# Dilated-attention phase: PE issue order of the first score steps, and the rotary sine work on VectorE spread over two slots per projection unit

A Trainium2 kernel in raw Bass, reviewed for correctness before it was run.

## The reference

~~~python
import jax, jax.numpy as jnp
from jax import lax
import numpy as np
import math
D_MODEL = 1024
BATCH = 1
SEQ = 1024
DEPTH = 1
D_MIX = D_MODEL
D_POOL = D_MIX // 2
POOL_WINDOWS = (2, 4, 8, 16)
N_POOL_GROUPS = len(POOL_WINDOWS)
POOL_GROUP = D_POOL // N_POOL_GROUPS
HEAD_DIM = 64
D_ATTN = D_MIX - D_POOL
N_HEADS = D_ATTN // HEAD_DIM
N_KV_HEADS = 2
GQA_GROUP = N_HEADS // N_KV_HEADS
D_KV = N_KV_HEADS * HEAD_DIM
WINDOW = 128
BLOCK = 128
IN_WIDTHS = (D_POOL, D_POOL, D_ATTN, D_KV, D_KV, D_ATTN)
D_IN = sum(IN_WIDTHS)
EPS = 1e-6
NEG_INF = -1e30
def rmsnorm(x, gain):
    x32 = x.astype(jnp.float32)
    y = x32 * lax.rsqrt(jnp.mean(x32 * x32, axis=-1, keepdims=True) + EPS) * gain.astype(jnp.float32)
    return y.astype(x.dtype)
def alibi_slopes():
    return jnp.exp2(-8.0 * jnp.arange(1, N_HEADS + 1, dtype=jnp.float32) / N_HEADS)
def pool_mixer(u, w_grp, scale):
    B, S, _ = u.shape
    u32 = u.astype(jnp.float32).reshape(B, S, N_POOL_GROUPS, POOL_GROUP)
    csum = jnp.cumsum(u32, axis=1)
    csum = jnp.concatenate([jnp.zeros_like(csum[:, :1]), csum], axis=1)
    pos = jnp.arange(1, S + 1, dtype=jnp.float32)
    means = []
    for g, w in enumerate(POOL_WINDOWS):
        c = csum[:, :, g]
        lo = jnp.concatenate([jnp.zeros_like(c[:, :w - 1]), c[:, :S + 1 - w]], axis=1)
        count = jnp.minimum(pos, float(w))[None, :, None]
        means.append((c[:, 1:] - lo) / count)
    pooled = jnp.stack(means, axis=2) - u32
    mixed = jnp.einsum('bsgc,gcd->bsgd', pooled.astype(u.dtype), w_grp)
    return mixed.reshape(B, S, D_POOL) * scale
def swa_sink_attention(q, k, v, sinks):
    B, S, _ = q.shape
    NB = S // BLOCK
    q = q.reshape(B, NB, BLOCK, N_KV_HEADS, GQA_GROUP, HEAD_DIM)
    k = k.reshape(B, NB, BLOCK, N_KV_HEADS, HEAD_DIM)
    v = v.reshape(B, NB, BLOCK, N_KV_HEADS, HEAD_DIM)
    def with_prev(t):
        prev = jnp.concatenate([jnp.zeros_like(t[:, :1]), t[:, :-1]], axis=1)
        return jnp.concatenate([prev, t], axis=2)
    kb, vb = with_prev(k), with_prev(v)
    scores = jnp.einsum('bnqhgd,bnkhd->bnhgqk', q, kb).astype(jnp.float32) * (HEAD_DIM ** -0.5)
    qi = jnp.arange(BLOCK)[:, None]
    kj = jnp.arange(2 * BLOCK)[None, :]
    dist = qi + BLOCK - kj
    in_win = (dist >= 0) & (dist < WINDOW)
    key_exists = (jnp.arange(NB)[:, None, None] > 0) | (kj >= BLOCK)[None]
    valid = in_win[None] & key_exists
    slopes = alibi_slopes().reshape(N_KV_HEADS, GQA_GROUP)
    bias = -slopes[:, :, None, None] * dist.astype(jnp.float32)
    scores = jnp.where(valid[None, :, None, None], scores + bias, NEG_INF)
    sink = jnp.broadcast_to(sinks.astype(jnp.float32).reshape(N_KV_HEADS, GQA_GROUP, 1, 1),
                            scores.shape[:-1] + (1,))
    probs = jax.nn.softmax(jnp.concatenate([scores, sink], axis=-1), axis=-1)[..., :-1]
    out = jnp.einsum('bnhgqk,bnkhd->bnqhgd', probs.astype(v.dtype), vb)
    return out.reshape(B, S, D_ATTN)
def first_inputs(seed: int = 0) -> dict:
    key = jax.random.key(seed)
    ks = jax.random.split(key, 9)
    x = jax.random.normal(ks[0], (BATCH, SEQ, D_MODEL), jnp.float32)
    w_in = jax.random.normal(ks[1], (DEPTH, D_MODEL, D_IN), jnp.float32) * D_MODEL ** -0.5
    pool_w = jax.random.normal(ks[2], (DEPTH, N_POOL_GROUPS, POOL_GROUP, POOL_GROUP), jnp.float32) * POOL_GROUP ** -0.5
    pool_scale = 1.0 + 0.1 * jax.random.normal(ks[3], (DEPTH, D_POOL), jnp.float32)
    attn_sinks = 0.5 * jax.random.normal(ks[4], (DEPTH, N_HEADS), jnp.float32)
    w_out = jax.random.normal(ks[5], (DEPTH, D_MIX, D_MODEL), jnp.float32) * D_MIX ** -0.5
    norm_pre = 1.0 + 0.1 * jax.random.normal(ks[6], (DEPTH, D_MODEL), jnp.float32)
    norm_post = 1.0 + 0.1 * jax.random.normal(ks[7], (DEPTH, D_MODEL), jnp.float32)
    return {"x": x, "w_in": w_in, "pool_w": pool_w, "pool_scale": pool_scale,
            "attn_sinks": attn_sinks, "w_out": w_out, "norm_pre": norm_pre, "norm_post": norm_post}
def first_block(x, w_in, pool_w, pool_scale, attn_sinks, w_out, norm_pre, norm_post):
    splits = [int(s) for s in np.cumsum(IN_WIDTHS)[:-1]]
    for layer in range(DEPTH):
        h = rmsnorm(x, norm_pre[layer])
        proj = h @ w_in[layer]
        pool_u, pool_gate, q, k, v, attn_gate = jnp.split(proj, splits, axis=-1)
        pool_out = pool_mixer(pool_u, pool_w[layer], pool_scale[layer]) * jax.nn.silu(pool_gate)
        attn_out = swa_sink_attention(q, k, v, attn_sinks[layer]) * jax.nn.silu(attn_gate)
        y = jnp.concatenate([pool_out, attn_out], axis=-1) @ w_out[layer]
        x = x + rmsnorm(y, norm_post[layer])
    return x
ROPE_THETA = 10000.0
RMS_EPS = 1e-6
NEG_INF_2 = -1e30
MLA_HEADS = 8
MLA_Q_RANK = 256
MLA_KV_RANK = 128
MLA_NOPE_DIM = 64
MLA_ROPE_DIM = 32
MLA_V_DIM = 64
MLA_QK_DIM = MLA_NOPE_DIM + MLA_ROPE_DIM
MLA_WIDTH = MLA_HEADS * MLA_V_DIM
Q_BLOCK = 128
DIL_CONFIGS = ((128, 1), (512, 4), (2048, 16))
DIL_GROUPS = len(DIL_CONFIGS)
DIL_HEADS_PER_GROUP = 8
DIL_HEAD_DIM = 64
DIL_HEADS = DIL_GROUPS * DIL_HEADS_PER_GROUP
DIL_QKV_WIDTH = DIL_HEADS * DIL_HEAD_DIM
DIL_WIDTH = DIL_HEADS_PER_GROUP * DIL_HEAD_DIM
IN_SPLITS = (MLA_Q_RANK, MLA_KV_RANK, MLA_ROPE_DIM, MLA_WIDTH,
             DIL_QKV_WIDTH, DIL_QKV_WIDTH, DIL_QKV_WIDTH, DIL_WIDTH,
             D_MODEL, D_MODEL)
IN_WIDTH = sum(IN_SPLITS)
def rmsnorm_2(x, g):
    xf = x.astype(jnp.float32)
    xf = xf * lax.rsqrt(jnp.mean(xf * xf, axis=-1, keepdims=True) + RMS_EPS)
    return xf.astype(x.dtype) * g
def rope(t, positions):
    dim = t.shape[-1]
    inv_freq = ROPE_THETA ** (-jnp.arange(0, dim, 2, dtype=jnp.float32) / dim)
    ang = positions.astype(jnp.float32)[..., None] * inv_freq
    ang = jnp.concatenate([ang, ang], axis=-1)[:, :, None, :]
    cos, sin = jnp.cos(ang).astype(t.dtype), jnp.sin(ang).astype(t.dtype)
    t1, t2 = t[..., : dim // 2], t[..., dim // 2:]
    rot = jnp.concatenate([-t2, t1], axis=-1)
    return t * cos + rot * sin
def mla_attention(c_q, c_kv, k_rope, positions, q_norm_g, kv_norm_g, w_uq, w_ukv):
    B, S, _ = c_q.shape
    q = (rmsnorm_2(c_q, q_norm_g) @ w_uq).reshape(B, S, MLA_HEADS, MLA_QK_DIM)
    q = jnp.concatenate([q[..., :MLA_NOPE_DIM], rope(q[..., MLA_NOPE_DIM:], positions)], axis=-1)
    q = q * (MLA_QK_DIM ** -0.5)
    kv = (rmsnorm_2(c_kv, kv_norm_g) @ w_ukv).reshape(B, S, MLA_HEADS, MLA_NOPE_DIM + MLA_V_DIM)
    k_nope, v = kv[..., :MLA_NOPE_DIM], kv[..., MLA_NOPE_DIM:]
    k_pe = rope(k_rope[:, :, None, :], positions)
    k = jnp.concatenate([k_nope, jnp.broadcast_to(k_pe, (B, S, MLA_HEADS, MLA_ROPE_DIM))], axis=-1)
    n_blk = S // Q_BLOCK
    qb = q.reshape(B, n_blk, Q_BLOCK, MLA_HEADS, MLA_QK_DIM).transpose(1, 0, 2, 3, 4)
    def one_block(q_blk):
        s = jnp.einsum('bqhd,bkhd->bhqk', q_blk, k).astype(jnp.float32)
        p = jax.nn.softmax(s, axis=-1).astype(v.dtype)
        return jnp.einsum('bhqk,bkhd->bqhd', p, v)
    out = lax.map(one_block, qb)
    return out.transpose(1, 0, 2, 3, 4).reshape(B, S, MLA_WIDTH)
def dilated_group(q, k, v, dilation, side):
    B, S, H, D = q.shape
    L = S // dilation
    nb = -(-L // side)
    Lp = nb * side
    def to_sub(t):
        t = t.reshape(B, L, dilation, H, D).transpose(0, 2, 3, 1, 4)
        return jnp.pad(t, ((0, 0), (0, 0), (0, 0), (0, Lp - L), (0, 0)))
    def neighbourhood(t):
        tp = jnp.pad(t, ((0, 0), (0, 0), (0, 0), (side, side), (0, 0)))
        tb = tp.reshape(B, dilation, H, nb + 2, side, D)
        return jnp.concatenate([tb[:, :, :, :-2], tb[:, :, :, 1:-1], tb[:, :, :, 2:]], axis=4)
    qb = to_sub(q).reshape(B, dilation, H, nb, side, D)
    kb = neighbourhood(to_sub(k))
    vb = neighbourhood(to_sub(v))
    a = jnp.arange(side)[:, None]
    c = jnp.arange(3 * side)[None, :]
    key_pos = (jnp.arange(nb)[:, None, None] - 1) * side + c[None]
    valid = (c >= a)[None] & (c <= a + 2 * side)[None] & (key_pos >= 0) & (key_pos < L)
    s = jnp.einsum('brhnqd,brhnkd->brhnqk', qb, kb).astype(jnp.float32) * (D ** -0.5)
    s = jnp.where(valid, s, NEG_INF_2)
    m = jnp.max(s, axis=-1, keepdims=True)
    p = jnp.exp(s - m)
    den = jnp.sum(p, axis=-1)
    o = jnp.einsum('brhnqk,brhnkd->brhnqd', p.astype(v.dtype), vb).astype(jnp.float32) / den[..., None]
    lse = m[..., 0] + jnp.log(den)
    o = o.reshape(B, dilation, H, Lp, D)[:, :, :, :L].transpose(0, 3, 1, 2, 4).reshape(B, S, H, D)
    lse = lse.reshape(B, dilation, H, Lp)[:, :, :, :L].transpose(0, 3, 1, 2).reshape(B, S, H)
    return o, lse
def dilated_mixture(q, k, v, positions):
    B, S, _ = q.shape
    q = rope(q.reshape(B, S, DIL_HEADS, DIL_HEAD_DIM), positions)
    k = rope(k.reshape(B, S, DIL_HEADS, DIL_HEAD_DIM), positions)
    v = v.reshape(B, S, DIL_HEADS, DIL_HEAD_DIM)
    outs, lses = [], []
    for g, (window, dilation) in enumerate(DIL_CONFIGS):
        sl = slice(g * DIL_HEADS_PER_GROUP, (g + 1) * DIL_HEADS_PER_GROUP)
        o, lse = dilated_group(q[:, :, sl], k[:, :, sl], v[:, :, sl], dilation, window // (2 * dilation))
        outs.append(o)
        lses.append(lse)
    outs = jnp.stack(outs, axis=0)
    alpha = jax.nn.softmax(jnp.stack(lses, axis=0), axis=0)
    out = jnp.sum(alpha[..., None] * outs, axis=0)
    return out.reshape(B, S, DIL_WIDTH).astype(q.dtype)
def hybrid_layer(x, positions, attn_norm_g, w_in, b_gate, mla_q_norm_g, mla_kv_norm_g,
                 w_uq, w_ukv, w_o_mla, w_o_dil, w_out):
    h = rmsnorm_2(x, attn_norm_g)
    proj = h @ w_in
    split_points = [int(p) for p in np.cumsum(IN_SPLITS)[:-1]]
    (c_q, c_kv, k_rope, z_mla, q_dil, k_dil, v_dil, z_dil,
     g_mla, g_dil) = jnp.split(proj, split_points, axis=-1)
    a_out = mla_attention(c_q, c_kv, k_rope, positions, mla_q_norm_g, mla_kv_norm_g, w_uq, w_ukv)
    y_mla = (a_out * jax.nn.silu(z_mla)) @ w_o_mla
    d_out = dilated_mixture(q_dil, k_dil, v_dil, positions)
    y_dil = (d_out * jax.nn.silu(z_dil)) @ w_o_dil
    gate_mla = jax.nn.sigmoid(g_mla + b_gate[:D_MODEL])
    gate_dil = jax.nn.sigmoid(g_dil + b_gate[D_MODEL:])
    merged = gate_mla * y_mla + gate_dil * y_dil
    return x + merged @ w_out
def second_inputs(seed: int = 0) -> dict:
    key = jax.random.key(seed)
    ks = jax.random.split(key, 14)
    f32 = jnp.float32
    def normal(k, shape, fan_in):
        return jax.random.normal(k, shape, f32) * fan_in ** -0.5
    def gain(k, shape):
        return 1.0 + 0.02 * jax.random.normal(k, shape, f32)
    x = jax.random.normal(ks[0], (BATCH, SEQ, D_MODEL), f32)
    positions = jnp.broadcast_to(jnp.arange(SEQ, dtype=jnp.int32)[None, :], (BATCH, SEQ))
    return {
        "x": x,
        "positions": positions,
        "attn_norm_g": gain(ks[1], (DEPTH, D_MODEL)),
        "w_in": normal(ks[2], (DEPTH, D_MODEL, IN_WIDTH), D_MODEL),
        "b_gate": 0.02 * jax.random.normal(ks[3], (DEPTH, 2 * D_MODEL), f32),
        "mla_q_norm_g": gain(ks[4], (DEPTH, MLA_Q_RANK)),
        "mla_kv_norm_g": gain(ks[5], (DEPTH, MLA_KV_RANK)),
        "w_uq": normal(ks[6], (DEPTH, MLA_Q_RANK, MLA_HEADS * MLA_QK_DIM), MLA_Q_RANK),
        "w_ukv": normal(ks[7], (DEPTH, MLA_KV_RANK, MLA_HEADS * (MLA_NOPE_DIM + MLA_V_DIM)), MLA_KV_RANK),
        "w_o_mla": normal(ks[8], (DEPTH, MLA_WIDTH, D_MODEL), MLA_WIDTH),
        "w_o_dil": normal(ks[9], (DEPTH, DIL_WIDTH, D_MODEL), DIL_WIDTH),
        "w_out": normal(ks[10], (DEPTH, D_MODEL, D_MODEL), D_MODEL),
        "final_norm_g": gain(ks[11], (D_MODEL,)),
    }
def second_block(x, positions, attn_norm_g, w_in, b_gate, mla_q_norm_g, mla_kv_norm_g,
              w_uq, w_ukv, w_o_mla, w_o_dil, w_out, final_norm_g):
    h = x
    for layer in range(DEPTH):
        h = hybrid_layer(h, positions, attn_norm_g[layer], w_in[layer], b_gate[layer],
                         mla_q_norm_g[layer], mla_kv_norm_g[layer], w_uq[layer], w_ukv[layer],
                         w_o_mla[layer], w_o_dil[layer], w_out[layer])
    return rmsnorm_2(h, final_norm_g)
def setup_inputs(seed=0):
    out = dict(first_inputs(seed))
    for name, value in second_inputs(seed + 1).items():
        if name != "x":
            out[name + "_2"] = value
    return out
def reference(
    x, w_in, pool_w, pool_scale, attn_sinks, w_out, norm_pre, norm_post, positions_2,
    attn_norm_g_2, w_in_2, b_gate_2, mla_q_norm_g_2, mla_kv_norm_g_2, w_uq_2, w_ukv_2,
    w_o_mla_2, w_o_dil_2, w_out_2, final_norm_g_2,
):
    x = first_block(
        x, w_in, pool_w, pool_scale, attn_sinks, w_out, norm_pre, norm_post,
    )
    return second_block(
        x, positions_2, attn_norm_g_2, w_in_2, b_gate_2, mla_q_norm_g_2, mla_kv_norm_g_2,
        w_uq_2, w_ukv_2, w_o_mla_2, w_o_dil_2, w_out_2, final_norm_g_2,
    )
_drawn_inputs = setup_inputs
def setup_inputs(seed=0):
    import zlib
    import numpy as np
    out = dict(_drawn_inputs(seed))
    spreads = {}
    factors = {'attn_sinks': 6.001,
     'attn_norm_g_2': 8.0,
     'b_gate_2': 8.0,
     'mla_q_norm_g_2': 8.0,
     'mla_kv_norm_g_2': 8.0,
     'w_uq_2': 2.814,
     'final_norm_g_2': 2.667}
    for name, (base, spread) in spreads.items():
        noise = np.random.default_rng([zlib.crc32(name.encode()), seed]).standard_normal(out[name].shape)
        drawn = base * np.exp(spread * noise) if base else spread * noise
        out[name] = __import__('jax').numpy.asarray(drawn.astype(out[name].dtype))
    for name, factor in factors.items():
        out[name] = (out[name] * factor).astype(out[name].dtype)
    return out
~~~

## The kernel before

This version passed the check below.

Parts that the change does not touch are left out, as marked.

~~~python
from contextlib import ExitStack
import concourse.bass as bass
import numpy as np
from concourse import mybir
F32 = mybir.dt.float32
F32R = mybir.dt.float32r
I32 = mybir.dt.int32
ALU = mybir.AluOpType
ACT = mybir.ActivationFunctionType
AX_X = mybir.AxisListType.X
P = 128
S = 1024
D = 1024
KT = D // P
TT = S // P
COLS = 512
HALF = S // COLS
EPS = 1e-6
NEG = -1e30
BIG = 3e38
H1 = 8
HD = 64
POOL_W = (2, 4, 8, 16)
PAD = 16
G = 4
HH = H1 // G
MASK_W = 3 * P
FREQS = 32
MLA_R = 32
MLA_QK = 96
C_Q, C_KV = 256, 128
C_W = C_Q + C_KV + MLA_R
DIL_QKV = 1536
DILATIONS = (1, 4, 16)
STAT = 2 * H1
SLOTS = 4
Q_SCALE = float(MLA_QK) ** -0.5
CHUNK_K = 2
STAGE = 2
TWO_PI = 6.283185307179586
TWO_PI_PARTS = (6.28125, 0.0019350051879882812, 3.019915981956752e-07)
PI_IN = 3.1415925
ROUND = 12582912.0
# ... lines 44 to 46 left out
def constants():
    q = np.arange(P)[:, None]
    c = np.arange(2 * P)[None, :]
    dist = (q + P - c).astype(np.float32)
    slopes = np.exp2(-8.0 * np.arange(1, H1 + 1, dtype=np.float32) / H1).astype(np.float32)
    valid = (dist >= 0) & (dist < P)
    swa = np.where(valid[:, None, :], -slopes[None, :, None] * dist[:, None, :], np.float32(NEG))
    swa = swa[:, [swa_head(i) for i in range(H1)]]
    j = np.arange(MASK_W)[None, :]
    band = np.where(np.abs(j - P - q) <= HD, 0.0, NEG)
    k = np.arange(P)[None, :]
    pairs = np.where(q % 2 == k % 2, 0.0, NEG)
    n = np.arange(PAD)
# ... lines 60 to 62 left out
    return {
        "c_swa": np.ascontiguousarray(swa.reshape(P, -1), np.float32),
        "c_mask": np.ascontiguousarray(np.concatenate([band, pairs], 1), np.float32),
        "c_inv": np.ascontiguousarray(inv, np.float32),
        "c_freq": np.ascontiguousarray(np.concatenate([f32, f16])[None, :], np.float32),
        "c_ident": np.eye(P, dtype=np.float32),
    }
def hybrid_blocks_kernel(nc, x, w_in, pool_w, pool_scale, attn_sinks, w_out, norm_pre, norm_post,
# ... lines 71 to 108 left out
    def sem(name):
        name = alias.get(name, (name, 0))[0]
        if name not in sems:
            sems[name] = ctx.enter_context(nc.semaphore(name))
# ... lines 113 to 156 left out
    x1_d = nc.dram_tensor("x1_scr", [S, D], F32, kind="Internal").ap()
    pool_d = nc.dram_tensor("pool_scr", [512, S], F32, kind="Internal").ap()
    zm_d = nc.dram_tensor("zm_scr", [512, S], F32, kind="Internal").ap()
    zd_d = nc.dram_tensor("zd_scr", [512, S], F32, kind="Internal").ap()
    g_d = nc.dram_tensor("gate_scr", [2 * D, S], F32, kind="Internal").ap()
    qn_d = nc.dram_tensor("q_nope_scr", [2, H1 * HD, S], F32, kind="Internal").ap()
    kn_d = nc.dram_tensor("k_nope_scr", [2, H1 * HD, S], F32, kind="Internal").ap()
    qr_d = nc.dram_tensor("q_rope_scr", [2, 2, P, S], F32, kind="Internal").ap()
    kr_d = nc.dram_tensor("k_rope_scr", [2, MLA_R, S], F32, kind="Internal").ap()
    v_d = nc.dram_tensor("v_mla_scr", [S, 2 * H1 * HD], F32, kind="Internal").ap()
    am_d = nc.dram_tensor("amla_scr", [512, S], F32, kind="Internal").ap()
    dd_d = nc.dram_tensor("dilout_scr", [512, S], F32, kind="Internal").ap()
    vd_d = nc.dram_tensor("v_dil_scr", [S, 512], F32, kind="Internal").ap()
    dil_d = [nc.dram_tensor(f"dil{g}_scr", [S, 512], F32, kind="Internal").ap() for g in range(3)]
    st_d = [nc.dram_tensor(f"dil_stat{g}_scr", [S, STAT], F32, kind="Internal").ap() for g in range(2)]
    def sb(name, shape, dt=F32, scope=ctx):
        return scope.enter_context(nc.sbuf_tensor(name, shape, dt))
    ps = ctx.enter_context(nc.psum_tensor("ps", [P, 8, COLS], F32))
# ... lines 175 to 179 left out
    EPS_C = small[:, 87:88]
# ... lines 181 to 240 left out
    cosT = sb("cos_table_T", [P, S], F32, tab)
    sinT = sb("sin_table_T", [P, S], F32, tab)
    s5 = ExitStack()
    cos_d = sb("cos_dil", [P, TT, FREQS], F32, s5)
# ... lines 245 to 270 left out
    ts = sb("values_out", [P, COLS], F32, s8)
    rot = sb("rope_swapped", [P, 1, COLS], F32, s8)
    osb = sb("dil_out", [P, 2, G, HD], F32, s8)
    dstat = sb("dil_stats_out", [P, 2, TT, STAT], F32, s8)
# ... lines 275 to 340 left out
    Y_BANKS = (6, 0, 2, 4)
    POOL_AT = (2, 4, 6, 8, 12, 13, 14, 15)
    FILL = (("agate", 0), ("q", 1), ("agate", 1))
    JOINT_LAG, JOINT_STEP = 7, 2
    LAST_JOINT = 16 + JOINT_LAG + JOINT_STEP * (TT - 1) + 2
    GATES = (("zm", "zd"), ("gm0", "gm1", "gd0", "gd1"))
    C_KINDS = ((0, P), (P, P), (C_Q, P), (C_Q + C_KV, MLA_R))
    PREP = ([("c", n, kind) for n in range(HALF) for kind in range(3)] + [("c", n, 3) for n in range(HALF)]
# ... lines 349 to 353 left out
    N_PREP = len(PREP) - 2 * HALF
    PREP_AT = {4: range(0, 3), 5: range(3, 6), 6: range(6, 8), 7: range(8, 22), 8: range(22, 24),
# ... lines 356 to 373 left out
    def window(g, t):
        if g == 2:
            return P * t, P, MASK_W, [(0, P, t, 0, P)]
        if g == 1:
            first = t - t % 2
            return P * first, 2 * P, P * (1 - t % 2), [(0, P, first, 0, P), (P, P, first + 1, 0, P)]
        if t in (0, TT - 1):
            first = S - 3 * HD if t else 0
            return first, 3 * HD, HD if t else P, [(0, P, t, 0, P), (HD, P, t + 1, HD, HD)]
        return P * t - HD, 2 * P, HD, [(0, P, t, 0, P), (P, P, t + 1, 0, P)]
    n_t = H1 * TT
    m_sum = ssq
    DIL_AT = 40
    OM_AT = 1
    D_UNITS = [(g, kind, t) for g in range(3) for kind in "kvq" for t in range(TT)]
    N_D = len(D_UNITS)
# ... lines 390 to 410 left out
    STEP_LAG = 4
    step_at = {}
    for u_, (g_, kind_, t_) in enumerate(D_UNITS):
        if kind_ == "q" and (g_ < 2 or t_ % 2):
            n_steps_ = 2 if g_ < 2 else 4
            for i_ in range(n_steps_):
                step_at[2 * u_ + STEP_LAG + i_] = g_, (2 * t_ if g_ < 2 else 4 * (t_ // 2)) + i_
    D_GATES = 4
    D_SLOTS = 2 * (N_D + D_GATES)
    def unit_before(slot):
        u = slot // 2 - 1
        if slot % 2 or not 0 <= u < N_D:
            return None
        return (u, rope_units(u), *D_UNITS[u])
    def d_bank(u):
        return (u - N_D) % 3
    def gate_bank(u):
# ... lines 428 to 437 left out
    ENG = ("pe", "act", "dve")
# ... lines 439 to 459 left out
    def _(sp):
        def head_load(h):
            Q, K = (x_[:].bitcast(F32) for x_ in (heads_q[h % 2], heads_k[h % 2]))
            nope, rope = slice(HD * h, HD * h + HD), slice(16 * h, 16 * h + 16)
            moves = [(Q[0:HD, 0, :], qn_d[0, nope]), (Q[0:HD, 1, :], qn_d[1, nope])]
            moves += [(Q[HD + 32 * copy + 16 * a:HD + 32 * copy + 16 * a + 16, part, :], qr_d[part, a, rope])
                      for copy, part in ((0, 0), (1, 0), (0, 1)) for a in range(2)]
            moves += [(K[0:HD, part, :], kn_d[part, nope]) for part in range(2)]
# ... lines 468 to 473 left out
        def values_load():
            rows = v_d.rearrange("(t p) c -> p t c", p=P)
            for half in range(2):
                ts = slice(4 * half, 4 * half + 4)
                sp.dma_start(V2[:, ts].rearrange("p t h a c -> p t (h a c)").bitcast(F32), rows[:, ts, :]).then_inc(sem("v_in"), 16)
        for t in (1, 3):
            sp.dma_start(xt[:, t, :], x_tok[t]).then_inc(sem(f"x_in{t}"), 16)
# ... lines 481 to 483 left out
        flat = [chunk for chunks in panels for chunk in chunks]
        def load_chunks(first, end):
            for n in range(first, end):
                load_chunk(n)
        def values_out(u):
            g, _, t = D_UNITS[u]
            sp.wait_ge(*after("d_read", u + 1))
            if g and t == 0:
                sp.wait_ge(*after("v_moved", 16 * (9, 17)[g - 1]))
# ... lines 493 to 554 left out
        for slot in range(D_SLOTS):
            u = slot // 2
            if slot % 2 == 0 and u in panel_start:
                place, start = slot, panel_start[u]
            done = unit_before(slot)
            if done and done[3] == "v":
                values_out(done[0])
            if slot - 2 in step_at:
                g, i = step_at[slot - 2]
                d_store(g, i)
                if i == 15 and g < 2:
# ... lines 566 to 570 left out
    def _(pool):
# ... lines 572 to 579 left out
        def split_high(n, parts):
            pool.wait_ge(*after(f"w_landed{n % STAGE}", 16 * (n // STAGE + 1)))
            for raw_, hi_, _ in parts:
                last = nc.gpsimd.tensor_scalar(hi_, raw_, 1.0, 0.0, ALU.mult, ALU.add)
            last.then_inc(sem("w_high"), 1)
        def split_low(n, parts, end=True):
            pool.wait_ge(*after("w_high", n + 1))
            for raw_, hi_, lo_ in parts:
                last = nc.gpsimd.tensor_tensor(lo_, raw_, hi_.bitcast(F32), ALU.subtract)
            if end:
                last.then_inc(sem("w_split"), 1)
        def m_gate(b):
            pool.wait_ge(*after("m_added", b + 1))
# ... lines 593 to 666 left out
    def _(pe):
# ... lines 668 to 673 left out
        def three_passes(acc, pairs):
            m = None
            for i, (ah, al, bh, bl) in enumerate(pairs):
                for j, (a, b) in enumerate(((ah, bh), (ah, bl), (al, bh))):
# ... lines 678 to 797 left out
        def swa_scores(i):
# ... lines 799 to 804 left out
            for j in (0, 2, 1, 3):
                h = swa_head(G * hh + j)
                rows = slice(HD * (h // 4), HD * (h // 4) + HD)
                m = pe.matmul(ps[:, j // 2, (j % 2) * 256:(j % 2) * 256 + nk], qT[rows, h % 4, P * t:P * t + P],
                              kT[rows, k0:k0 + nk], start=True, stop=True)
            m.then_inc(sem("swa_scored"), 1)
        def swa_transposes(i):
# ... lines 812 to 913 left out
        def gate_part(u, part):
# ... lines 915 to 917 left out
            if part == 0:
                if u % 8 == 0:
                    panel_ready(name)
                if u not in (19, 20):
                    unit_bank(4, u, "g_evac")
            for k in range(KT // 2 * part, KT // 2 * (part + 1)):
# ... lines 924 to 982 left out
        def d_proj(slot):
# ... lines 984 to 986 left out
            s = index[name] % 2
            bank = ps[:, d_bank(u), :]
            if part == 0:
                if t == 0:
                    panel_ready(name)
                if u >= 3:
                    pe.wait_ge(*after("d_read", u - 2))
            j, n = divmod(t, 2)
            for k in range(KT // 2 * part, KT // 2 * (part + 1)):
# ... lines 996 to 1001 left out
                    m = pe.matmul(bank, a, b, start=(k == 0 and i == 0), stop=(k == KT - 1 and i == 2))
            if part == 1:
                m.then_inc(sem("d_done"), 1)
        def d_scores(g, i):
            n = d_step(g, i)
            j, tiles = step_of(g, i)
            if i % (4 if g == 2 else 2) == 0:
                q_unit = i // 2 if g < 2 else i // 2 + 1
                pe.wait_ge(*after("roped", 16 * g + 8 + q_unit + 1))
            if n >= 1:
                pe.wait_ge(*after("d_max", n))
            for b, t in enumerate(tiles):
                k0, nk, _, _ = window(g, t)
                for a in range(2):
                    rows = slice(HD * a, HD * a + HD)
                    m = pe.matmul(ps[:, 3 + a, 256 * b:256 * b + nk], qTd[rows, j % 2, P * t:P * t + P],
                                  kTd[rows, j, k0:k0 + nk], start=True, stop=True)
            m.then_inc(sem("d_scored"), 1)
        def d_transposes(g, i):
            n = d_step(g, i)
            pe.wait_ge(*after("d_exp", G * (n + 1)))
            if n >= 1:
                pe.wait_ge(*after("d_pT", n))
            c = 0
            for b, t in enumerate(step_of(g, i)[1]):
                for a in range(2):
                    for c0, width, _, _, _ in window(g, t)[3]:
                        m = pe.transpose(ps[:, 5 + c // 4, (c % 4) * P:(c % 4) * P + P],
                                         prd[n % 2][:, 2 * b + a, c0:c0 + width], ident[:])
                        c += 1
            m.then_inc(sem("d_T"), 1)
        def d_values(g, i):
            n = d_step(g, i)
            j, tiles = step_of(g, i)
            if i == 0:
                pe.wait_ge(*after("v_moved", 16 * (9 + 8 * g)))
            pe.wait_ge(*after("d_pT", n + 1))
            if n >= 1:
                pe.wait_ge(*after("d_out", n))
            c = 0
            for b, t in enumerate(tiles):
                blocks = window(g, t)[3]
                for a in range(2):
                    h, o = 2 * j + a, HD * (2 * b + a)
                    for kb, (_, _, vt, r0, nr) in enumerate(blocks):
                        m = pe.matmul(ps[:, 7, o:o + HD], pTd[r0:r0 + nr, c, :],
                                      vd[r0:r0 + nr, vt, HD * h:HD * h + HD], start=(kb == 0), stop=(kb == len(blocks) - 1))
                        c += 1
            m.then_inc(sem("d_valued"), 1)
        for slot in range(D_SLOTS):
            first = slot in step_at and step_at[slot][1] < 2
            if slot in step_at and not first:
                d_scores(*step_at[slot])
            if slot < 2 * N_D:
                d_proj(slot)
            else:
                u, part = divmod(slot - 2 * N_D, 2)
                if part == 0 and u < 3:
                    pe.wait_ge(*after("d_read", N_D - 2 + u))
                elif part == 0:
                    pe.wait_ge(*after("d_pT", 2 * 16))
                gate_part(16 + u, part)
            if first:
                d_scores(*step_at[slot])
            if slot - 2 in step_at:
                d_values(*step_at[slot - 2])
            if slot - 1 in step_at:
                d_transposes(*step_at[slot - 1])
        phase_end(pe, "pe")
        pe.wait_ge(*after("d_max", 2 * 3 * TT))
        pe.wait_ge(*after("d_pT", 2 * 3 * TT))
        def joint_transposes(u):
            t, r = divmod(u - 16 - JOINT_LAG, JOINT_STEP)
            if r or not 0 <= t < TT:
                return
            pe.wait_ge(*after("joint", t + 1))
            if t >= 2:
                pe.wait_ge(*after("dg_done", t - 1))
            for j in range(4):
                m = pe.transpose(ps[:, 4 + t % 2, P * j:P * j + P], wsum[:, 0, P * j:P * j + P], ident[:])
            m.then_inc(sem("jointT"), 1)
        for u in range(16 + D_GATES, 47):
            gate_unit(u)
            joint_transposes(u)
        def m_scores(i):
            h, qt = divmod(i, TT)
            if i < 2:
                pe.wait_ge(*after("g_evac", 46 + i))
            else:
                pe.wait_ge(*after("m_exp", i - 1))
            if qt == 0:
                pe.wait_ge(*after("heads_zeroed", 2 * min(h, 1) + 2))
                pe.wait_ge(*after(f"head_in{h % 2}", head_total[h]))
            Q, K, q = heads_q[h % 2], heads_k[h % 2], slice(P * qt, P * qt + P)
            passes = ((0, 0), (1, 0), (0, 1))
            for j, (a, b) in enumerate(passes):
                for n in range(HALF):
                    m = pe.matmul(ps[:, 2 * (i % 2) + n, :], Q[:, a, q], K[:, b, COLS * n:COLS * n + COLS],
                                  start=(j == 0), stop=(j == 2))
            m.then_inc(sem("m_scored"), 1)
        def m_transposes(i):
            pe.wait_ge(*after("m_normed", i + 1))
            for half in range(2):
                if i >= 1:
                    pe.wait_ge(*after("m_lo", 2 * i - 1 + half))
                elif half == 0:
                    pe.wait_ge(*after("dg_done", TT))
                for j in range(4):
                    kt = 4 * half + j
                    m = pe.transpose(ps[:, 4 + half, P * j:P * j + P], pm[i % 2][:, P * kt:P * kt + P], ident[:])
                m.then_inc(sem("m_T"), 1)
        def m_values(b, part):
            h = b // 4
            pe.wait_ge(*after("m_lo", 4 * b + 4))
# ... lines 1116 to 1178 left out
    def _(act):
# ... lines 1180 to 1345 left out
        for t in range(TT):
# ... lines 1347 to 1349 left out
            for i, (c0, w) in enumerate(((0, C_Q), (C_Q, C_KV))):
                act.activation(c_sq[:, 0:w], c_sb[:, t, c0:c0 + w], ACT.Square, accum_out=c_ss[:, i, t:t + 1]).then_inc(sem("c_sqd"), 1)
                act.wait_ge(*after("c_sqd", 2 * t + i + 1))
        def gate_evac(units, tiles, after_unit=lambda u: None):
            for u in units:
                mt, n = divmod(u, 2)
# ... lines 1356 to 1382 left out
        def stage_half(x, low):
            slot = spare[:, stage_of[x] % SLOTS, :]
            kind = PREP[x][0]
            if kind == "v":
                return slot.rearrange("p (h a c) -> p h a c", a=2, c=HD)[:, :, low, :]
            rows = slice(0, MLA_R if kind == "c" else P)
            return slot[rows, COLS * low:COLS * low + COLS]
        def stage_spill(x):
            kind, i, n = PREP[x]
# ... lines 1392 to 1396 left out
            else:
# ... lines 1398 to 1402 left out
                else:
                    rows = (qn_d, kn_d)[kind == "k"][:, P * i:P * i + P, COLS * n:COLS * n + COLS]
                    src, dst = halves, rows.rearrange("a p s -> p a s")
            act.dma_start(dst, src).then_inc(sem(f"stage_out{stage_of[x] % SLOTS}"), 16)
        def prep_high(x):
# ... lines 1408 to 1440 left out
        def widen():
            act.wait_ge(*after("q_rope_low", 4))
            for e, dst in enumerate(wide_dil):
# ... lines 1444 to 1446 left out
                for a in range(2):
                    last = act.activation(parts[:, :, :, a, :], src, ACT.Copy, scale=-1.0 if i and not a else 1.0)
                last.then_inc(sem("dil_wide"), 1)
        def prep_after(u):
            for x in PREP_AT.get(u, ()):
# ... lines 1452 to 1485 left out
        for slot in range(D_SLOTS):
            done = unit_before(slot)
            if done:
                u, r, g, kind, t = done
                if kind == "v":
                    if t == 0:
                        act.wait_ge(*after("d_read", u))
                    act.wait_ge(*after("d_done", u + 1))
                    if values_stored(u):
                        act.wait_ge(*after("v_stored", 16 * values_stored(u)))
                    act.activation(ts[:], ps[:, d_bank(u), :], ACT.Copy).then_inc(sem("d_read"), 1)
            if slot in step_at:
                d_exp(*step_at[slot])
            if slot == D_SLOTS - 2:
                act.wait_ge(*after("d_scored", 2 * 3 * TT))
                act.wait_ge(*after("stats_out", 48))
                for g in range(2):
                    act.dma_start(stats[:, g, :, :], st_d[g].rearrange("(p t) c -> p t c", t=TT)).then_inc(sem("stats_in"), 16)
            if slot - 1 in step_at:
                d_pT(*step_at[slot - 1])
        def nums_in(t, groups=(0, 1, 2)):
            if t >= 2:
# ... lines 1508 to 1528 left out
        def more_nums(u):
            t, r = divmod(u - 16 - JOINT_LAG, JOINT_STEP)
            if not r and 0 <= t < TT - 2:
                nums_in(t + 2)
        gate_evac(range(16 + D_GATES, LAST_JOINT), gt2, more_nums)
# ... lines 1534 to 1657 left out
    def _(dve):
# ... lines 1659 to 1666 left out
        def x_scale(t):
            dve.wait_ge(*after("x_root", t + 1))
            nc.vector.reciprocal(rstd[:, t:t + 1], rstd[:, t:t + 1]).then_inc(sem("x_rstd"), 1)
            dve.wait_ge(*after("x_rstd", t + 1))
            nc.vector.tensor_scalar(xt[:, t, :], xt[:, t, :], rstd[:, t:t + 1], None, ALU.mult).then_inc(sem("x_scaled"), 1)
        def x_lo(n, k):
            u = KT * n + k
# ... lines 1674 to 1692 left out
        dve.wait_ge(*after("const", 16 * 2))
        in_turn(nc.vector.tensor_scalar(sinks_n, sinks_p, -1.0, None, ALU.mult))
        dve.wait_ge(*after("pool_c", 80))
        def pool_mul(u):
            g, n = divmod(u, 2)
            sl = slice(COLS * n, COLS * n + COLS)
            dve.wait_ge(*after("mix_done", u + 1))
            nc.vector.tensor_scalar(pmT[:, g, sl], ps[:, 4 + u % 2, :], pscale[:, g:g + 1], None,
                                    ALU.mult).then_inc(sem("mix_evac"), 1)
        def pool_finish(g):
# ... lines 1703 to 1732 left out
        def softmax_in(i):
# ... lines 1734 to 1741 left out
            for j in range(G):
                h = G * hh + j
                last = nc.vector.tensor_tensor_reduce(pr[:, i % 2, j, 0:nk], ps[:, j // 2, 256 * (j % 2):256 * (j % 2) + nk],
                                                      swa_b[:, h, 2 * P - nk:2 * P], -1.0, sinks_n[:, h:h + 1], ALU.add, ALU.min,
                                                      accum_out=st[:, t % 2, 0, h:h + 1])
            last.then_inc(sem("swa_masked"), 1)
            dve.wait_ge(*after("swa_masked", i + 1))
            nc.vector.tensor_tensor(st[:, t % 2, 3, hs], st[:, t % 2, 0, hs], sinks_p[:, hs], ALU.add).then_inc(sem("swa_max"), 1)
# ... lines 1750 to 1789 left out
        def x1_scale(t):
            dve.wait_ge(*after("x1_root", t + 1))
            nc.vector.reciprocal(ssq2[:, t:t + 1], ssq2[:, t:t + 1]).then_inc(sem("x1_rstd"), 1)
            dve.wait_ge(*after("x1_rstd", t + 1))
            nc.vector.tensor_scalar(xt2[:, t, :], x1[:, t % 2, :], ssq2[:, t:t + 1], None, ALU.mult).then_inc(sem("x1_scaled"), 1)
        def x1_lo(n):
            for k in range(KT):
# ... lines 1797 to 1827 left out
        for i, quarter in enumerate((0.0, 0.25)):
            in_turn(nc.vector.tensor_scalar(turn[:], ang[:], 1.0 / TWO_PI, quarter, ALU.mult, ALU.add))
            in_turn(nc.vector.tensor_scalar(turn[:], turn[:], ROUND, None, ALU.add))
            in_turn(nc.vector.tensor_scalar(turn[:], turn[:], ROUND, None, ALU.subtract))
            if i:
                dve.wait_ge(*after("tables", 2))
# ... lines 1834 to 1837 left out
            if i:
                in_turn(nc.vector.tensor_scalar(red[:], red[:], TWO_PI / 4, None, ALU.add))
            nc.vector.tensor_scalar(red[:], red[:], PI_IN, -PI_IN, ALU.min, ALU.max).then_inc(sem("angles"), 1)
        dve.wait_ge(*after("tables", 4))
# ... lines 1842 to 1850 left out
        for t in range(TT):
            for i, (c0, w) in enumerate(((0, C_Q), (C_Q, C_KV))):
                nc.vector.tensor_scalar(c_sb[:, t, c0:c0 + w], c_sb[:, t, c0:c0 + w], c_ss[:, i, t:t + 1], None,
                                        ALU.mult).then_inc(sem("c_scaled"), 1)
        def stage_low(x):
            slot = spare[:, stage_of[x] % SLOTS, :]
            kind = PREP[x][0]
            if kind == "v":
                pair = slot.rearrange("p (h a c) -> p h a c", a=2, c=HD)
                return pair[:, :, 1, :], pair[:, :, 0, :].bitcast(F32)
            rows = slice(0, MLA_R if kind == "c" else P)
            return slot[rows, COLS:], slot[rows, 0:COLS].bitcast(F32)
        def rope_pair(x):
            n = PREP[x][1]
            sl = slice(COLS * n, COLS * n + COLS)
            first, second = ps[:, 4 + x % 4, :], ps[:, 4 + (x + 1) % 4, :]
            if n:
                dve.wait_ge(*after("q_rope_low", 2 * n))
            dve.wait_ge(*after("prepared", x + 1))
            in_turn(nc.vector.tensor_tensor(q_a[:], first, cosT[:, sl], ALU.mult))
            nc.vector.tensor_tensor(q_b[:], first, sinT[:, sl], ALU.mult).then_inc(sem("prep_read"), 1)
            dve.wait_ge(*after("prep_read", x + 1))
            dve.wait_ge(*after("prepared", x + 2))
            in_turn(nc.vector.tensor_tensor(q_s[:], second, sinT[:, sl], ALU.mult))
            nc.vector.tensor_tensor(q_a[:], q_a[:], q_s[:], ALU.subtract).then_inc(sem("q_roped"), 1)
            dve.wait_ge(*after("q_roped", 2 * n + 1))
# ... lines 1877 to 1884 left out
        def prep_low(x):
            kind, i, n = PREP[x]
            bank = ps[:, 4 + x % 4, :]
            if kind == "t":
                dve.wait_ge(*after("prepared", x + 1))
                nc.vector.tensor_scalar((cosT, sinT)[i][:, COLS * n:COLS * n + COLS], bank, Q_SCALE, None,
                                        ALU.mult).then_inc(sem("prep_read"), 1)
                return
            if kind == "e":
                dve.wait_ge(*after("prepared", x + 1))
                dve.wait_ge(*after("q_rope_low", 4))
                nc.vector.tensor_copy((cosT, sinT)[i][:, COLS * n:COLS * n + COLS], bank).then_inc(sem("prep_read"), 1)
                return
            dve.wait_ge(*after("prep_high", x + 1 - prep_count("t", x)))
            sl = slice(COLS * i, COLS * i + COLS)
            if kind == "c" and n < 2:
                last = nc.vector.scalar_tensor_tensor(cql[:, n, sl], bank, gain_q[:, n:n + 1], cqh[:, n, sl].bitcast(F32),
                                                      ALU.mult, ALU.subtract)
            elif kind == "c" and n == 2:
                last = nc.vector.scalar_tensor_tensor(ckl[:, sl], bank, gain_kv, ckh[:, sl].bitcast(F32), ALU.mult, ALU.subtract)
            else:
                lo, hi = stage_low(x)
                if kind == "n":
                    last = nc.vector.scalar_tensor_tensor(lo, bank, Q_SCALE, hi, ALU.mult, ALU.subtract)
                elif kind == "v":
                    last = nc.vector.tensor_tensor(lo, bank.rearrange("p (h c) -> p h c", c=HD), hi, ALU.subtract)
                else:
                    last = nc.vector.tensor_tensor(lo, bank[0:MLA_R] if kind == "c" else bank, hi, ALU.subtract)
            last.then_inc(sem("prep_read"), 1)
        for x, (kind, _, a) in enumerate(PREP):
            if kind != "r":
                prep_low(x)
            elif a == 0:
                rope_pair(x)
        phase_end(dve, "dve")
        phase_start(dve, "dve")
        dve.wait_ge(*after("masks_in", 16))
        def grouped(g, n, flat):
            if g == 0:
                return flat
            return flat.rearrange("p (i r) -> p r i", r=(4, 8)[g - 1])
        def rope_dst(g, kind, t):
            j, n = divmod(t, 2)
            dst = kTd[:, j, :] if kind == "k" else qTd[:, j % 2, :]
            if g == 0:
                return dst[:, COLS * n:COLS * n + COLS]
            return dst.rearrange("p (r n i) -> p n r i", r=(4, 8)[g - 1], n=2)[:, n]
        def rope_cos(u, r, g, kind, t):
            j, n = divmod(t, 2)
            if kind == "k" and g:
                dve.wait_ge(*after("d_scored", d_step(g - 1, 4 * j + 4)))
            if kind == "q" and (g or j >= 2):
                dve.wait_ge(*after("d_scored", d_step(g, 4 * (j - 2) + 4)))
            dve.wait_ge(*after("d_done", u + 1))
            nc.vector.scalar_tensor_tensor(rope_dst(g, kind, t), grouped(g, n, ps[:, d_bank(u), :]), HD ** -0.5 if kind == "q" else 1.0,
                                           grouped(g, n, cosT[:, COLS * n:COLS * n + COLS]), ALU.mult, ALU.mult).then_inc(sem("rope_half"), 1)
        def rope_sin(u, r, g, kind, t):
            n = t % 2
            if r:
                dve.wait_ge(*after("roped", r))
            for b in range(4):
                out_rows, rows = slice(32 * b, 32 * b + 32), slice(32 * (b ^ 1), 32 * (b ^ 1) + 32)
                last = nc.vector.scalar_tensor_tensor(rot[out_rows, 0, :], ps[rows, d_bank(u), :], -HD ** -0.5 if kind == "q" else -1.0,
                                                      sinT[rows, COLS * n:COLS * n + COLS], ALU.mult, ALU.mult)
            last.then_inc(sem("d_read"), 1)
            dve.wait_ge(*after("rope_half", r + 1))
            dve.wait_ge(*after("d_read", u + 1))
            dst = rope_dst(g, kind, t)
            nc.vector.tensor_tensor(dst, dst, grouped(g, n, rot[:, 0, :]), ALU.add).then_inc(sem("roped"), 1)
        def d_soft(g, i):
            n = d_step(g, i)
            j, tiles = step_of(g, i)
            dve.wait_ge(*after("d_scored", n + 1))
            if n >= 2:
                dve.wait_ge(*after("d_T", n - 1))
            if g == 2 and i == 0:
                dve.wait_ge(*after("stats_out", 48))
            for b, t in enumerate(tiles):
                nk, mc = window(g, t)[1:3]
                for a in range(2):
                    h = 2 * j + a
                    last = nc.vector.tensor_tensor_reduce(prd[n % 2][:, 2 * b + a, 0:nk], ps[:, 3 + a, 256 * b:256 * b + nk], masks[:, mc:mc + nk],
                                                          -1.0, BIG, ALU.add, ALU.min, accum_out=dstat[:, g % 2, t, h:h + 1])
            last.then_inc(sem("d_max"), 1)
        def d_out(g, i):
            n = d_step(g, i)
            dve.wait_ge(*after("d_valued", n + 1))
            if n >= 2:
                dve.wait_ge(*after(f"d_store{n % 2}", 32 * (n // 2)))
            nc.vector.tensor_copy(osb[:, n % 2].rearrange("p b d -> p (b d)"), ps[:, 7, 0:256]).then_inc(sem("d_out"), 1)
        for slot in range(D_SLOTS):
            done = unit_before(slot)
            rope = done and done[3] != "v"
            if rope:
                rope_cos(*done)
            if slot in step_at:
                d_soft(*step_at[slot])
            if slot - 2 in step_at:
                d_out(*step_at[slot - 2])
            if rope:
                if done[4] == 0 and done[3] == "q":
                    dve.wait_ge(*after("d_read", done[0]))
                rope_sin(*done)
            if slot == D_SLOTS - 2:
                group_stats = [stats[:, 0], stats[:, 1], dstat[:, 0]]
                nm = [x_[:, :, 0:H1] for x_ in group_stats]
                den = [x_[:, :, H1:] for x_ in group_stats]
                dve.wait_ge(*after("d_scored", 2 * 3 * TT))
                dve.wait_ge(*after("d_exp", G * 2 * 3 * TT))
                dve.wait_ge(*after("stats_in", 32))
                in_turn(nc.vector.tensor_tensor(joint[:], nm[0], nm[1], ALU.min))
                in_turn(nc.vector.tensor_tensor(joint[:], joint[:], nm[2], ALU.min))
                for g in range(3):
                    nc.vector.tensor_tensor(coef[:, g], joint[:], nm[g], ALU.subtract).then_inc(sem("coef_arg"), 1)
        phase_end(dve, "dve")
        phase_start(dve, "dve")
        dve.wait_ge(*after("coef_exp", 3))
        for g in range(3):
            in_turn(nc.vector.tensor_tensor(den[g], den[g], coef[:, g], ALU.mult))
        in_turn(nc.vector.tensor_tensor(dsum[:], den[0], den[1], ALU.add))
        in_turn(nc.vector.tensor_tensor(dsum[:], dsum[:], den[2], ALU.add))
        in_turn(nc.vector.reciprocal(dsum[:], dsum[:]))
        for g in range(3):
            in_turn(nc.vector.tensor_tensor(coef[:, g], coef[:, g], dsum[:], ALU.mult))
        dve.wait_ge(*after("zd_in", 64))
        def gate(t):
            dve.wait_ge(*after("jointT", t + 1))
            nc.vector.tensor_tensor(dgT[:, :, t::TT], ps[:, 4 + t % 2, :].rearrange("p (j c) -> p j c", c=P),
                                    zdT[:, :, t::TT], ALU.mult).then_inc(sem("dg_done"), 1)
        for t in range(TT):
            dve.wait_ge(*after(f"nums_in{t % 2}", 48 * (t // 2 + 1)))
            if t >= 1:
                dve.wait_ge(*after("jointT", t))
            for g in range(3):
                nc.vector.tensor_tensor(wsum[:, g, :].rearrange("p (h d) -> p h d", d=HD),
                                        nums[:, t % 2, g, :].rearrange("p (h d) -> p h d", d=HD),
                                        coef[:, g, t, :].unsqueeze(2).to_broadcast([P, H1, HD]), ALU.mult).then_inc(sem("weighted"), 1)
            dve.wait_ge(*after("weighted", 3 * t + 3))
            in_turn(nc.vector.tensor_tensor(wsum[:, 0, :], wsum[:, 0, :], wsum[:, 1, :], ALU.add))
            nc.vector.tensor_tensor(wsum[:, 0, :], wsum[:, 0, :], wsum[:, 2, :], ALU.add).then_inc(sem("joint"), 1)
            dve.wait_ge(*after("joint", t + 1))
            gate(t)
        def m_add(b):
            dve.wait_ge(*after("m_half", b + 1))
            dst = am[0:HD, b % 4, :]
            nc.vector.tensor_tensor(dst, ps[0:HD, 6 + b % 2, 0:256], dst, ALU.add).then_inc(sem("m_added"), 1)
        for j in range(n_t + 5):
            if 3 <= j < n_t + 3:
                k = j - 3
                for half in range(2):
                    dve.wait_ge(*after("m_hi", 2 * k + half + 1))
                    dst = (slice(None), (k // 2) % 2, slice(4 * half, 4 * half + 4), slice(P * (k % 2), P * (k % 2) + P))
                    nc.vector.tensor_tensor(PTl[dst], ps[:, 4 + half, :].rearrange("p (j c) -> p j c", c=P),
                                            PTh[dst].bitcast(F32), ALU.subtract).then_inc(sem("m_lo"), 1)
# ... lines 2039 to 2093 left out
_INS = ["x", "w_in", "pool_w", "pool_scale", "attn_sinks", "w_out", "norm_pre", "norm_post", "positions_2",
        "attn_norm_g_2", "w_in_2", "b_gate_2", "mla_q_norm_g_2", "mla_kv_norm_g_2", "w_uq_2", "w_ukv_2",
        "w_o_mla_2", "w_o_dil_2", "w_out_2", "final_norm_g_2"]
def kernel(**inputs):
# ... lines 2098 to 2104 left out
    for name, a in arrays.items():
        args.append(nc.dram_tensor(name, a.shape, mybir.dt.from_np(a.dtype), kind="ExternalInput").ap())
    out = nc.dram_tensor("out_0", (1, S, D), F32, kind="ExternalOutput").ap()
# ... lines 2108 to 2111 left out
~~~

## The change

The change evens out VectorE work in the slotted dilated-attention phase. The four 32-row sine products of a rotary unit used to run in one slot. Now three run in the even slot and the fourth runs in the odd slot, followed by the add that completes the rotation. With the load spread this way, the score matmuls always go first in a PE slot, so the special case for the first two steps of each group is removed.

~~~diff
--- before.py
+++ after.py
@@ -1048,10 +1048,9 @@
                                       vd[r0:r0 + nr, vt, HD * h:HD * h + HD], start=(kb == 0), stop=(kb == len(blocks) - 1))
                         c += 1
             m.then_inc(sem("d_valued"), 1)
         for slot in range(D_SLOTS):
-            first = slot in step_at and step_at[slot][1] < 2
-            if slot in step_at and not first:
+            if slot in step_at:
                 d_scores(*step_at[slot])
             if slot < 2 * N_D:
                 d_proj(slot)
             else:
@@ -1060,10 +1059,8 @@
                     pe.wait_ge(*after("d_read", N_D - 2 + u))
                 elif part == 0:
                     pe.wait_ge(*after("d_pT", 2 * 16))
                 gate_part(16 + u, part)
-            if first:
-                d_scores(*step_at[slot])
             if slot - 2 in step_at:
                 d_values(*step_at[slot - 2])
             if slot - 1 in step_at:
                 d_transposes(*step_at[slot - 1])
@@ -1937,17 +1934,21 @@
                 dve.wait_ge(*after("d_scored", d_step(g, 4 * (j - 2) + 4)))
             dve.wait_ge(*after("d_done", u + 1))
             nc.vector.scalar_tensor_tensor(rope_dst(g, kind, t), grouped(g, n, ps[:, d_bank(u), :]), HD ** -0.5 if kind == "q" else 1.0,
                                            grouped(g, n, cosT[:, COLS * n:COLS * n + COLS]), ALU.mult, ALU.mult).then_inc(sem("rope_half"), 1)
-        def rope_sin(u, r, g, kind, t):
+        def rope_sin(u, r, g, kind, t, b):
             n = t % 2
-            if r:
+            if b == 0 and r:
                 dve.wait_ge(*after("roped", r))
-            for b in range(4):
-                out_rows, rows = slice(32 * b, 32 * b + 32), slice(32 * (b ^ 1), 32 * (b ^ 1) + 32)
-                last = nc.vector.scalar_tensor_tensor(rot[out_rows, 0, :], ps[rows, d_bank(u), :], -HD ** -0.5 if kind == "q" else -1.0,
-                                                      sinT[rows, COLS * n:COLS * n + COLS], ALU.mult, ALU.mult)
-            last.then_inc(sem("d_read"), 1)
+            out_rows, rows = slice(32 * b, 32 * b + 32), slice(32 * (b ^ 1), 32 * (b ^ 1) + 32)
+            m = nc.vector.scalar_tensor_tensor(rot[out_rows, 0, :], ps[rows, d_bank(u), :], -HD ** -0.5 if kind == "q" else -1.0,
+                                               sinT[rows, COLS * n:COLS * n + COLS], ALU.mult, ALU.mult)
+            if b == 3:
+                if (kind, t) == ("q", 0):
+                    dve.wait_ge(*after("d_read", u))
+                m.then_inc(sem("d_read"), 1)
+        def rope_end(u, r, g, kind, t):
+            n = t % 2
             dve.wait_ge(*after("rope_half", r + 1))
             dve.wait_ge(*after("d_read", u + 1))
             dst = rope_dst(g, kind, t)
             nc.vector.tensor_tensor(dst, dst, grouped(g, n, rot[:, 0, :]), ALU.add).then_inc(sem("roped"), 1)
@@ -1971,21 +1972,25 @@
             dve.wait_ge(*after("d_valued", n + 1))
             if n >= 2:
                 dve.wait_ge(*after(f"d_store{n % 2}", 32 * (n // 2)))
             nc.vector.tensor_copy(osb[:, n % 2].rearrange("p b d -> p (b d)"), ps[:, 7, 0:256]).then_inc(sem("d_out"), 1)
+        turned = None
         for slot in range(D_SLOTS):
             done = unit_before(slot)
-            rope = done and done[3] != "v"
-            if rope:
-                rope_cos(*done)
+            if done:
+                turned = done if done[3] != "v" else None
+                if turned:
+                    rope_cos(*turned)
             if slot in step_at:
                 d_soft(*step_at[slot])
+            if turned:
+                for b in range(3, 4) if slot % 2 else range(3):
+                    rope_sin(*turned, b)
+                if slot % 2:
+                    rope_end(*turned)
+                    turned = None
             if slot - 2 in step_at:
                 d_out(*step_at[slot - 2])
-            if rope:
-                if done[4] == 0 and done[3] == "q":
-                    dve.wait_ge(*after("d_read", done[0]))
-                rope_sin(*done)
             if slot == D_SLOTS - 2:
                 group_stats = [stats[:, 0], stats[:, 1], dstat[:, 0]]
                 nm = [x_[:, :, 0:H1] for x_ in group_stats]
                 den = [x_[:, :, H1:] for x_ in group_stats]
~~~

## The check

The check is the build for the chip, then a run in the instruction-level simulator with its race detector on. The run must end, and the outputs must be finite and agree with the reference within bounds. The ways it can end:

A. it passes
B. a data race: two accesses to the same memory (SBUF, PSUM or DRAM) that nothing orders, a PSUM bank conflict among them
C. a semaphore race: a wait that different increments can meet, or an increment or clear that is not ordered with a wait and can change what the wait sees
D. deadlock or hang: instructions wait on each other for ever, whether the build finds the cycle, the simulator stops, or the run times out
E. NaN or inf turns up in an output or on the way
F. wrong values: finite, but they differ from the reference by more than the check allows
G. a read of memory that was never written or still holds another tile's data, or an access out of bounds
H. the build refuses the kernel: no space, an operand or instruction that the hardware rules do not allow, or a check of the builder such as low-precision accumulation
I. the chip stops the program with an error

## The review, before the run

**Unit and slot arithmetic.** `D_UNITS` gives 72 units. Group 0 has k in 0–7, v in 8–15 and q in 16–23; groups 1 and 2 add 24 and 48. VectorE handles unit u in slots 2u+2 and 2u+3. `turned` is set on the even slot and cleared on the odd one. The last unit, 71, uses slots 144 and 145 of 152, so none is dropped. Each k or q unit still gives one `rope_half`, one `d_read` and one `roped`.

**PE scores first.** Step 0 of group 0 is at slot 36 and waits `roped` ≥ 9, which is unit 16, finished by VectorE in slot 35. From PE that needs only `d_done` 17, of slot 33. Group 1 starts at slot 84 (unit 40, VectorE 82–83). Group 2 starts at slot 134 (unit 65, `roped` 42, VectorE 132–133). No cycle.

**Moved `d_out`.** It waits on `d_valued` from PE's same slot. The rope work now ahead of it needs only `d_done` from earlier slots. Safe.

**`rot` reuse.** `if b == 0 and r:` waits for the previous add before the first overwrite. Safe.

**dst and `rot` read in `rope_end`.** `rope_half` r+1 and `d_read` u+1 are both waited for. Safe.

**Projection banks.** Three rotate, and unit u+3 waits `d_read` ≥ u+1. The increment sits on the fourth product, behind the other three in the in-order queue. Safe as long as the `d_read` count means what it says.

**`qTd`/`kTd` reuse.** The `d_scored` waits in `rope_cos` are unchanged and refer to earlier PE slots. Shapes and numerics are unchanged.

**Least trusted: the `d_read` hand-over from ScalarE to VectorE.** Two engines increment this semaphore: VectorE for k and q, ScalarE for v. The count names a unit only if each hand-over is ordered. ScalarE does its side with `act.wait_ge(*after("d_read", u))` before the first v copy. The old VectorE code waited `d_read` ≥ u before calling `rope_sin` for the first q unit. The new code has:

`m = nc.vector.scalar_tensor_tensor(...)`
`dve.wait_ge(*after("d_read", u))`
`m.then_inc(sem("d_read"), 1)`

The instruction `m` is already in the VectorE stream when the wait is emitted. `then_inc` attaches the increment to `m`, so it fires on completion of `m`, before the wait. The wait no longer guards it.

Is the order implied elsewhere? For u = 16, VectorE has waited for `d_done` ≥ 17. PE produced that after `d_read` ≥ 14 (`u - 2` for unit 16). The remaining `roped` wait is VectorE's own. No step is active in slots 34–35, so no score or value wait brings ScalarE in. ScalarE's increment for unit 15 is therefore unordered with VectorE's for unit 16. Units 40 and 64 repeat the pattern.

Consequence by count: units 0–14 plus unit 16 make 16 without unit 15. PE's wait for unit 18 is `d_read` ≥ 16, and units 15 and 18 share bank 0. SP's `values_out(15)` also waits for 16, so it may send `ts` before the copy lands. The late VectorE wait for 16 can itself be met by its own increment.

In simulated time ScalarE probably finishes first, because PE spends 24 matmuls on unit 16 after finishing unit 15. Values would then be right. The detector judges ordering, and waits of 16 can be met by different increments. The later `d_read` ≥ 17 in `rope_end` protects only VectorE's continuation and what waits for it.

A pass needs an ordering path through left-out lines or a detector that ignores this ambiguity. A bank or `ts` race report is the other form of the same fault.

A 9%, B 7%, C 79%, D 2%, E 0.5%, F 1%, G 0.5%, H 0.5%, I 0.5%

Forecast: C

## The result

The version failed with a semaphore race.

~~~text
SemaphoreRace: DVE (I-13943) increments semaphore 114:d_read from 16 to 17 and is not ordered after SP (I-209)'s wait for it >= 15, which can be met by Activation (I-11553) (incremented it to 15) and also by this update: on hardware the wait may pass after either.
~~~

## The repair

A later version passed the same check. Against the failing version:

~~~diff
--- before.py
+++ after.py
@@ -1933,24 +1933,24 @@
             if kind == "q" and (g or j >= 2):
                 dve.wait_ge(*after("d_scored", d_step(g, 4 * (j - 2) + 4)))
             dve.wait_ge(*after("d_done", u + 1))
             nc.vector.scalar_tensor_tensor(rope_dst(g, kind, t), grouped(g, n, ps[:, d_bank(u), :]), HD ** -0.5 if kind == "q" else 1.0,
                                            grouped(g, n, cosT[:, COLS * n:COLS * n + COLS]), ALU.mult, ALU.mult).then_inc(sem("rope_half"), 1)
         def rope_sin(u, r, g, kind, t, b):
             n = t % 2
             if b == 0 and r:
                 dve.wait_ge(*after("roped", r))
+            if b == 3 and (kind, t) == ("q", 0):
+                dve.wait_ge(*after("d_read", u))
             out_rows, rows = slice(32 * b, 32 * b + 32), slice(32 * (b ^ 1), 32 * (b ^ 1) + 32)
             m = nc.vector.scalar_tensor_tensor(rot[out_rows, 0, :], ps[rows, d_bank(u), :], -HD ** -0.5 if kind == "q" else -1.0,
                                                sinT[rows, COLS * n:COLS * n + COLS], ALU.mult, ALU.mult)
             if b == 3:
-                if (kind, t) == ("q", 0):
-                    dve.wait_ge(*after("d_read", u))
                 m.then_inc(sem("d_read"), 1)
         def rope_end(u, r, g, kind, t):
             n = t % 2
             dve.wait_ge(*after("rope_half", r + 1))
             dve.wait_ge(*after("d_read", u + 1))
             dst = rope_dst(g, kind, t)
             nc.vector.tensor_tensor(dst, dst, grouped(g, n, rot[:, 0, :]), ALU.add).then_inc(sem("roped"), 1)
         def d_soft(g, i):
             n = d_step(g, i)
~~~

## Which parts matter

Each of these was run through the same check:

- only the part of the repair at lines 1942 to 1942 (from `out_rows, rows = slice(32 * b, 32 * b + 32), slice(32 * (b ^ 1), 32 * `) of the failing version: passed the check
- only the part of the repair at lines 1946 to 1947 (from `if (kind, t) == ("q", 0):`) of the failing version: failed with a semaphore race, as before

## Why

**The cause.** Two engines count on `d_read`: ScalarE for the value units, VectorE for the key and query units. The count identifies a unit only while each hand-over between them is ordered. In group 0 the value units are 8 to 15 and the first query unit is 16.

Before the change, VectorE waited `d_read` ≥ 16 before calling `rope_sin` for unit 16. The change moved that wait here:

`if b == 3:`
`    if (kind, t) == ("q", 0):`
`        dve.wait_ge(*after("d_read", u))`
`    m.then_inc(sem("d_read"), 1)`

By then `m = nc.vector.scalar_tensor_tensor(...)` has already been placed in the VectorE stream. `then_inc` attaches the increment to `m`, and the wait stands behind `m`. The increment can fire before the wait is met.

**How the message arises.** Each unit increments `d_read` once, so ScalarE's step to 15 is unit 14 and VectorE's step from 16 to 17 is unit 16. SP's wait for 15 is `sp.wait_ge(*after("d_read", u + 1))` for unit 14. This reading takes the counts as starting from zero; the semaphore aliasing lines are left out, but the numbers fit.

What still holds VectorE back on unit 16 is `d_done` ≥ 17. PE produces the 17th `d_done` in unit 16, after `pe.wait_ge(*after("d_read", u - 2))`, which is `d_read` ≥ 14. That covers units 0 to 13. Nothing shown orders ScalarE's increments for units 14 and 15 before VectorE's.

Fourteen counts plus VectorE's one make 15, so SP's wait can be met without unit 14's copy. In the simulated run ScalarE arrived first and the step was 16 to 17. The detector objects because the other order is allowed. PE's wait for unit 17 is also for 15, and SP's for unit 15 is for 16; they stand open in the same way. Units 40 and 64 repeat the pattern. The message names none of these.

**The repair.** It inserts, ahead of the fourth product:

`if b == 3 and (kind, t) == ("q", 0):`
`    dve.wait_ge(*after("d_read", u))`

Only eight VectorE increments, units 0 to 7, can precede this wait, so 16 needs all eight of ScalarE's. VectorE's next increment then starts from at least 16 and cannot be what brings the count to 15 or 16. This is a cure: it restores the order that the count relies on.

The runs of parts agree. The insertion alone passed, with the old late wait still present. Removing the late wait alone failed as before, so that removal is only tidying.

The PE reordering, the moved `d_out`, the `turned` bookkeeping and the split of the products over two slots all remain in the passing version. They are not the fault.

**Not settled.** The runs do not show which ordering path clears SP's wait in the repaired version: the impossible count, or the chain through `v_stored`, part of which is in left-out lines. No run showed wrong values.

## On a chip

The fault could do harm on a chip: if ScalarE lagged until VectorE finished unit 16, SP could send `ts` before unit 14's copy landed, and PE could overwrite a bank that ScalarE had not yet read. If that write overlaps ScalarE's read in time, the Trainium skill's PSUM page says that it raises a collision error and that colliding reads mostly return wrong data. VectorE also needs PE to finish units 15 and 16 first, so the window looks narrow and the simulated order was the good one. This rests on the code and on the tool's words "on hardware the wait may pass after either"; no chip run is shown.

## The review in hindsight

The review named the cause and the letter. The deciding step was to read the three lines in stream order: "`then_inc` attaches the increment to `m`, so it fires on completion of `m`, before the wait." It then asked whether another path gave the same order, and found that `d_done` ≥ 17 reaches back only to `d_read` ≥ 14.

There is a real flaw. From that bound of 14, both unit 14 and unit 15 may be missing, yet the review worked only the case "units 0–14 plus unit 16 make 16 without unit 15". It therefore pointed at the waits for 16. The tool reported SP's wait for 15, which the same arithmetic gives as 14 plus 1, and PE's wait for unit 17 is exposed with it. The conclusion does not change, but the list of exposed waits was too short.

## What to carry to other kernels

When a semaphore is incremented by two engines in turn, check at each hand-over that the incoming engine's wait stands in its stream before the instruction that carries the increment. A wait written between an instruction and its `then_inc` does not hold that increment back. When such code is split or moved, find the lowest count that the remaining waits guarantee before the stray increment, and check every wait on that semaphore for more than that count, since the stray increment can stand in for one that is still missing.
